# A change to a kernel

A Trainium2 kernel in Tile for eight cores. Each change is traced through the code before it is run; then its result is given, and at the end why.

## The inputs

From the reference program:

~~~python
D_MODEL = 2048
BATCH = 1
SEQ = 256
DEPTH = 2
PLE_DIM = 256
N_EVEN = (DEPTH + 1) // 2
N_ODD = DEPTH // 2
CHUNK = 64
CONV_W = 4
EPS = 1e-6
A_DK = 128
A_WIDTH = D_MODEL // 2
A_HEADS = A_WIDTH // A_DK
A_DV = A_WIDTH // A_HEADS
A_QK = A_HEADS * A_DK
B_WIDTH = D_MODEL // 2
B_BLOCK = 128
B_BLOCKS = B_WIDTH // B_BLOCK
LRU_C = 8.0
C_DK = 128
C_DV = 256
C_WIDTH = D_MODEL
C_HEADS = C_WIDTH // C_DV
C_QK = C_HEADS * C_DK
EVEN_IN = 2 * A_QK + 2 * A_WIDTH + 2 * B_WIDTH
EVEN_MIX = A_WIDTH + B_WIDTH
ODD_IN = 2 * C_QK + 3 * C_WIDTH + 2 * C_HEADS
ODD_MIX = C_WIDTH
kernel_name = "hybrid_hgrn2_rglru_mlstm_trunk"
~~~

The reference program's inputs, by name, type and shape, before any split over the cores:

~~~text
x: bfloat16 [1, 256, 2048]
p: bfloat16 [2, 1, 256, 256]
e_norm: bfloat16 [1, 2048]
e_w_in: bfloat16 [1, 2048, 6144]
a_lb_logits: bfloat16 [2, 1024]
a_norm: bfloat16 [1, 1024]
b_conv_w: bfloat16 [1, 4, 1024]
b_conv_b: bfloat16 [1, 1024]
b_w_r: bfloat16 [1, 8, 128, 128]
b_b_r: bfloat16 [1, 1024]
b_w_i: bfloat16 [1, 8, 128, 128]
b_b_i: bfloat16 [1, 1024]
b_lambda: bfloat16 [1, 1024]
e_w_out: bfloat16 [1, 2048, 2048]
o_norm: bfloat16 [1, 2048]
o_w_in: bfloat16 [1, 2048, 8208]
c_conv_w: bfloat16 [1, 4, 2048]
c_conv_b: bfloat16 [1, 2048]
c_b_i: bfloat16 [1, 8]
c_b_f: bfloat16 [1, 8]
c_norm: bfloat16 [1, 2048]
o_w_out: bfloat16 [1, 2048, 2048]
ple_w: bfloat16 [2, 256, 2048]
ple_norm: bfloat16 [2, 2048]
ple_gate_w: bfloat16 [2, 2048, 2048]
final_norm: bfloat16 [2048]
~~~

## The kernel

This version passes the check below. Parts that the changes do not touch are left out, as marked.

~~~python
import math
import numpy as np
import ml_dtypes
import concourse.bass as bass
from concourse import mybir
from concourse.libnrt import PhysicalAddress, get_dma_mask_from_physical
BF = mybir.dt.bfloat16
F32 = mybir.dt.float32
F16 = mybir.dt.float16
AF = mybir.ActivationFunctionType
OP = mybir.AluOpType
EPS = 1e-6
GRP = [list(range(8))]
def input_shard_spec():
    a = ("core_a", "core_b", "hbm")
    b = ("hbm", "core_a", "core_b")
    return {
        "x": (None, None, "hbm"),
        "e_norm": (None, "hbm"),
        "e_w_in": (None, "hbm", None),
        "a_lb_logits": (None, a),
        "a_norm": (None, a),
# ... lines 23 to 39 left out
    }
def _consts():
    bf = ml_dtypes.bfloat16
    i = np.arange(128)
    ident = np.eye(128, dtype=np.float32)
    s, t = i[:, None], i[None, :]
    masks = [s == t]
    for n in (1, 2, 4, 8, 16, 32, 64):
        masks.append((s // (2 * n) == t // (2 * n)) & ((s // n) % 2 == 0) & ((t // n) % 2 == 1))
    masks = np.stack(masks, 1).astype(bf)
    upper = (s <= t).astype(np.float32)
    cb = np.concatenate([masks.reshape(128, 1024), upper.astype(bf), np.where(s <= t, 0.0, 1e30).astype(bf)], 1)
    return ident.astype(bf), cb
def kernel(tc, ins, outs):
# ... lines 54 to 61 left out
    V, S, G, T = nc.vector, nc.scalar, nc.gpsimd, nc.tensor
    par_v = pidv % 2
    oth_a = (pida + 1) % 2
    pair = pid // 2
    SYNC = mybir.DependencyInfo(mybir.DependencyClass.Sync, mybir.DependencyReason.DATA)
# ... lines 67 to 70 left out
    ):
        cnt = [0]
        phase = {}
        def sb(shape, dt=F32, name=None, keep=False, tag=None):
            cnt[0] += 1
            nm = f"{name or 't'}_{cnt[0]}"
            if tag:
                return ap.tile(shape, dt, name=nm, tag=tag)
            if keep:
                return ap.tile(shape, dt, name=nm)
            size = math.prod(shape[1:]) * (4 if dt == F32 else 2)
            size = -(-size // 256) * 256
            j = phase.get(size, 0)
            phase[size] = j + 1
            return ap.tile(shape, dt, name=nm, tag=f"s{size}_{j}")
        def psum(bank, dt=F32):
            cnt[0] += 1
            return pp.tile([128, 512 if dt == F32 else 1024], dt, name=f"ps_{cnt[0]}", tag=f"b{bank}")
        def mm(o, l, r, st, sp):
            return T.matmul(o, l, r, start=st, stop=sp, skip_group_check=True)
        loads = []
        def load(dst, src, parts=1):
            n = dst.shape[1] // parts
            for i in range(parts):
                sl = slice(i * n, (i + 1) * n)
                d = nc.sync.dma_start(out=dst[:, sl], in_=src[:, sl])
                if len(loads) >= DEPTH:
                    tc.add_manual_dep(d.ins, loads[-DEPTH].ins.name, SYNC, reason="few loads ahead of an exchange")
                loads.append(d)
        def table(name):
            S.preload_act_table_set(name)
        DEPTH = 3
        LNEXP, TANH = "natural_log_exp_and_others", "exp_and_others"
        bR = lambda r: (r % 2) * 4 + r // 2
        ident = wp.tile([128, 128], BF, name="ident")
        nc.scalar.dma_start(out=ident[:], in_=ident_d[:, :])
        xn = wp.tile([128, 2, 1024], BF, name="xn", tag="xn")
        for h in range(2):
            nc.sync.dma_start(out=xn[:, h, :], in_=ins["x"][0, h * 128:(h + 1) * 128, :])
        rr = lambda n: n.rearrange("o (r c) -> (o r) c", c=128)
        rows_a = wp.tile([8, 128], BF, name="rows_a")
        rows_b = wp.tile([11, 128], BF, name="rows_b")
        rows_c = wp.tile([16, 128], BF, name="rows_c")
# ... lines 114 to 121 left out
        rowt = wp.tile([1, 514], BF, name="rowt")
        ew = ins["e_w_in"][0].rearrange("(k p) c -> p k c", p=128)
        we = {}
        masks = wp.tile([128, 10, 128], BF, name="masks")
        wri = wp.tile([128, 2, 128], BF, name="wri")
        for nm, gi in (("f", 1), ("q", 0), ("xb", 4), ("i", 2), ("za", 3), ("zb", 5)):
            wi = len(we)
            if wi % 2 == 0:
                wpair = wp.tile([128, 2, 8, 256], BF, name=f"we_{wi}", tag=f"wr{wi // 2}")
# ... lines 131 to 137 left out
        xc_nat = wp.tile([128, 2, 256], BF, name="xc_nat")
        ple = wp.tile([128, 2, 2, 2, 256], BF, name="ple", tag="xn")
# ... lines 140 to 143 left out
        weo = wp.tile([128, 16, 256], BF, name="weo", tag="weo")
# ... lines 145 to 161 left out
        wg = [wp.tile([128, 16, 256], BF, name="wg0")]
        load(wg[0][:], kp(ins["ple_gate_w"][0]), 4)
        ow = kp(ins["o_w_in"][0])
        wkq = wp.tile([128, 16, 256], BF, name="wkq")
        load(wkq[:], ow[:, :, bass.ds(par * 1024 + pair * 256, 256)], 4)
        wv = wp.tile([128, 16, 272], BF, name="wv")
        wog = wp.tile([128, 16, 256], BF, name="wog")
        wz = wp.tile([128, 16, 256], BF, name="wz", tag="wr0")
        woo = wp.tile([128, 16, 256], BF, name="woo", tag="wr1")
        wg.append(wp.tile([128, 16, 256], BF, name="wg1", tag="wr2"))
# ... lines 172 to 177 left out
        ev_x = wp.tile([128, 2], F32, name="ev_x")
        ev_u = {nm: wp.tile([128, 256], F16, name=f"ev_u{nm}") for nm in we}
        ev_kq = wp.tile([128, 259], F16, name="ev_kq")
        ev_y = [wp.tile([128, 8, 2, 128], F16, name=f"ev_y{h}") for h in range(2)]
        ev_h1 = [wp.tile([128, 8, 2, 128], BF, name=f"ev_h1{h}") for h in range(2)]
        ev_h2 = [wp.tile([128, 8, 2, 128], BF, name=f"ev_h2{h}") for h in range(2)]
        ev_y2 = [wp.tile([128, 8, 2, 128], F16, name=f"ev_y2{h}") for h in range(2)]
        ev_h3 = [wp.tile([128, 8, 2, 128], BF, name=f"ev_h3{h}") for h in range(2)]
        ev_f = [wp.tile([128, 8, 258], BF, name=f"ev_f{h}") for h in range(2)]
        ev_ple = wp.tile([8, 512], F32, name="ev_ple")
        ev_ss = wp.tile([8, 256], F32, name="ev_ss")
# ... lines 189 to 195 left out
        slot = {r.name: cc.sems[i] for i, r in enumerate(recvs)}
        def gather(dst, src, pat):
            sem = slot[dst.name]
            inc = cc.remote_dma_broadcast_einops(dst[:], src, remote_sem=sem, repeat=pat)
            cc.wait_inc(sem, inc, acquire=[dst[:]])
        def swap(buf, dst, src):
            sem = slot[buf.name]
            for arm in tc.SwitchCoreId([mybir.EngineType.Pool], n=128):
                me = arm.pa.phys
                pa = PhysicalAddress.from_phys(me ^ 1)
                mask = get_dma_mask_from_physical(me, me ^ 1)
                cc.remote_dma(dst, src, remote_sem=sem, pid=pa.pnc, routing_id=pa.rid, dma_engine_mask=mask)
            cc.wait_inc(sem, bin(mask).count("1"), acquire=[buf[:]])
        table(LNEXP)
        ones_w = wp.tile([128, 512], BF, name="ones_w")
        V.memset(ones_w[:], 1.0)
        ones_bf = ones_w[:, 0:128]
        def warm(n, bank):
            t = psum(bank)
            for _ in range(n):
                mm(t[:], ones_bf, ones_w[:], True, True)
        ones_f = wp.tile([128, 128], F32, name="ones_f")
        V.memset(ones_f[:], 1.0)
        def const_col(val, p=128):
            t = wp.tile([p, 1], F32, name=f"cc{cnt[0]}")
            cnt[0] += 1
            V.memset(t[:], val)
            return t
# ... lines 224 to 228 left out
        lna_c = const_col(2.0 * lnalpha + math.log(EPS))
        ssx = sb([128, 2], F32, "ssx")
        hT = sb([128, 8, 256], F16, "hT")
        sqk = hT[:].rearrange("p k t -> p (k t)")[:, 0:1024]
        sqj = hT[:].rearrange("p k t -> p (k t)")[:, 1024:2048]
        identf = wp.tile([128, 128], F32, name="identf")
        enc = wp.tile([128, 8], F32, name="enc")
        V.tensor_copy(identf[:], ident[:])
        V.tensor_tensor_reduce(sqk, xn[:, 0, :], xn[:, 0, :], 1.0, 0.0, OP.mult, OP.add, ssx[:, 0:1])
        S.activation(sqj, xn[:, 1, :], AF.Square, accum_out=ssx[:, 1:2])
        swap(ev_x, ev_x[:], ssx[:])
        warm(8, 0)
        tps = []
        for h in range(2):
            tp = psum(5 + h, BF)
            for j in range(8):
                T.transpose(tp[:, j * 128:(j + 1) * 128], xn[:, h, j * 128:(j + 1) * 128], ident[:])
            tps.append(tp)
            if h == 0:
                pca = psum(4, BF)
                T.transpose(pca[:, 0:8], rows_a[:, :], ident[0:8, 0:8])
                V.tensor_scalar(out=enc[:], in0=pca[:, 0:8], scalar1=1.0 / 16, scalar2=None, op0=OP.mult)
        warm(4, 0)
        for h in range(2):
            V.tensor_tensor(
                out=hT[:, :, h * 128:(h + 1) * 128], in0=tps[h][:].rearrange("p (k t) -> p k t", k=8),
                in1=enc[:].unsqueeze(2).to_broadcast([128, 8, 128]), op=OP.mult)
        rsx = sb([128, 2], F32, "rsx")
        V.tensor_add(rsx[:], ssx[:], ev_x[:])
        S.activation(rsx[:], rsx[:], AF.Ln, scale=1.0 / 2048, bias=eps_c[:])
        S.activation(rsx[:], rsx[:], AF.Exp, scale=-0.5, bias=ln16_c[:])
        drs = sb([128, 2, 128], F32, "drs")
        for h in range(2):
            V.tensor_scalar(out=drs[:, h, :], in0=identf[:], scalar1=rsx[:, h:h + 1], scalar2=None, op0=OP.mult)
        def s1_mm(nm, p, a):
            for k in range(8):
                mm(p[:, a * 256:(a + 1) * 256], we[nm][:, k, a * 128:(a + 1) * 128], hT[:, k, :], k == 0, k == 7)
        def s1_send(nm, p):
            snd = sb([128, 256], F16, "snd")
            S.activation(snd[:], p[:, bass.ds(oth_a * 256, 256)], AF.Copy)
            swap(ev_u[nm], ev_u[nm][:], snd[:])
        def s1_sum(nm, p, out, tmp=None):
            us = out if tmp is None else tmp
            V.tensor_add(us, p[:, bass.ds(par_v * 256, 256)], ev_u[nm][:])
            V.tensor_mul(out, us, rsxb[:])
        f_ps = psum(0)
# ... lines 275 to 284 left out
        pcol = wp.tile([128, 11], F32, name="pcol")
        V.tensor_copy(pcol[:], pcb[:, 0:11])
        col = lambda i: pcol[:, i:i + 1]
        prm = wp.tile([128, 16], F32, name="prm")
# ... lines 289 to 294 left out
        V.tensor_scalar(out=prm[:, 8:9], in0=col(10), scalar1=-1.0, scalar2=0.0, op0=OP.mult, op1=OP.max)
        V.tensor_scalar(out=prm[:, 11:13], in0=pcol[:, 8:10], scalar1=0.5, scalar2=None, op0=OP.mult)
        V.tensor_scalar(out=prm[:, 13:14], in0=col(2), scalar1=0.5, scalar2=None, op0=OP.mult)
        hb_r, hb_i, anh = prm[:, 11:12], prm[:, 12:13], prm[:, 13:14]
        def mkdiag(cols, base, nm):
            d = wp.tile([128, 4, 128], BF, name=f"diag_{nm}")
            for j in range(4):
                V.tensor_scalar(out=d[:, j, :], in0=ident[:], scalar1=cols[:, base + j:base + j + 1], scalar2=None, op0=OP.mult)
            return d
        diag_b = mkdiag(pcol, 3, "b")
        V.tensor_add(prm[:, 8:9], prm[:, 8:9], prm[:, 7:8])
        V.tensor_scalar(out=prm[:, 9:10], in0=prm[:, 8:9], scalar1=4.0, scalar2=None, op0=OP.mult)
        V.tensor_scalar(out=prm[:, 10:11], in0=prm[:, 8:9], scalar1=-4.0, scalar2=None, op0=OP.mult)
        sp4, nsp4 = prm[:, 9:10], prm[:, 10:11]
        xbp = sb([128, 259], F16, "xbp")
        V.memset(xbp[:, 0:3], 0.0)
        q_ps = psum(1)
        s1_mm("q", q_ps, 0)
        s1_mm("q", q_ps, 1)
        s1_send("q", q_ps)
        uf = sb([128, 256], F32, "uf")
        s1_sum("f", f_ps, uf[:])
        thf = sb([128, 256], F32, "thf", tag="thA")
        S.activation(thf[:], uf[:], AF.Tanh, scale=0.5)
        V.tensor_scalar(out=prm[:, 2:3], in0=prm[:, 1:2], scalar1=-0.25, scalar2=0.25, op0=OP.mult, op1=OP.add)
        V.tensor_scalar(out=prm[:, 3:4], in0=prm[:, 1:2], scalar1=0.25, scalar2=0.75, op0=OP.mult, op1=OP.add)
        V.tensor_scalar(out=prm[:, 4:5], in0=prm[:, 1:2], scalar1=0.25, scalar2=-0.25, op0=OP.mult, op1=OP.add)
        c1, c0, nc1 = prm[:, 2:3], prm[:, 3:4], prm[:, 4:5]
        x_ps = psum(2)
        s1_mm("xb", x_ps, 0)
        s1_mm("xb", x_ps, 1)
        s1_send("xb", x_ps)
        F = [sb([128, 256], F32, "fg")]
        V.tensor_scalar(out=F[0][:], in0=thf[:], scalar1=c1, scalar2=c0, op0=OP.mult, op1=OP.add)
        K = [sb([128, 256], F16, "K0")]
        V.tensor_scalar(out=K[0][:], in0=thf[:], scalar1=nc1, scalar2=c1, op0=OP.mult, op1=OP.add)
        uq = sb([128, 256], F32, "uq")
        s1_sum("q", q_ps, uq[:])
        thq = sb([128, 256], F32, "thq", tag="thB")
        S.activation(thq[:], uq[:], AF.Tanh, scale=0.5)
        def view(t, n):
            return t[:].rearrange("p (b two n) -> p b two n", two=2, n=n)
        def halves(i):
            n = 1 << i
            Fv = F[i][:].rearrange("p (b two) -> p b two", two=2)
            nb = 128 // n
            return n, nb, Fv, Fv[:, :, 0:1].to_broadcast([128, nb, n]), Fv[:, :, 1:2].to_broadcast([128, nb, n])
        def k_level(i):
            n, nb, Fv, bq, bk = halves(i)
            K.append(sb([128, 256], F16, "K"))
            S.activation(view(K[-1], n)[:, :, 1, :], view(K[i], n)[:, :, 1, :], AF.Copy)
            V.tensor_mul(view(K[-1], n)[:, :, 0, :], view(K[i], n)[:, :, 0, :], bk)
            F.append(sb([128, nb], F32, "F2"))
            V.tensor_mul(F[-1][:].unsqueeze(2), Fv[:, :, 0:1], Fv[:, :, 1:2])
        def q_level(i):
            n, nb, Fv, bq, bk = halves(i)
            Q.append(sb([128, 256], F16, "Q"))
            S.activation(view(Q[-1], n)[:, :, 0, :], view(Q[i], n)[:, :, 0, :], AF.Copy)
            V.tensor_mul(view(Q[-1], n)[:, :, 1, :], view(Q[i], n)[:, :, 1, :], bq)
        def score(l, q):
            for h in range(2):
                hs = slice(h * 128, (h + 1) * 128)
                mm(at_ps[h, l // 4][:, (l % 4) * 128:(l % 4 + 1) * 128], K[max(l - 1, 0)][:, hs], q[:, hs], True, True)
        k_level(0)
        Q0 = sb([128, 256], F16, "Q0")
        V.scalar_tensor_tensor(out=Q0[:], in0=thq[:], scalar=1.0, in1=uq[:], op0=OP.add, op1=OP.mult)
        Q = [sb([128, 256], F16, "Q1")]
        V.tensor_mul(Q[0][:], Q0[:], F[0][:])
        at_ps = {(h, b): psum(4 + 2 * h + b) for h in range(2) for b in range(2)}
        v_ps = psum(3)
        v3 = v_ps[:].rearrange("p (h f) -> p h f", h=2)
        for h in range(2):
            for k in range(8):
                mm(v_ps[:, h * 256:(h + 1) * 256], hT[:, k, h * 128:(h + 1) * 128], we["i"][:, k, :], k == 0, k == 7)
        k_level(1)
        q_level(0)
        sndv = sb([128, 2, 128], F16, "snd")
        S.activation(sndv[:], v3[:, :, bass.ds(oth_a * 128, 128)], AF.Copy)
        swap(ev_u["i"], ev_u["i"][:], sndv[:].rearrange("p h f -> p (h f)"))
        s1_sum("xb", x_ps, xbp[:, 3:259], sb([128, 256], F32, "uxb")[:])
        k_level(2)
        q_level(1)
        za_ps = psum(0)
        s1_mm("za", za_ps, 0)
        score(0, Q0)
        score(1, Q[0])
        cv_ps = psum(2)
        for j in range(4):
            mm(cv_ps[:, 0:256], diag_b[:, j, :], xbp[:, j:j + 256], j == 0, j == 3)
        xc = sb([128, 256], F16, "xc")
        S.activation(xc[:], cv_ps[:, 0:256], AF.Identity, bias=col(7))
        s1_mm("za", za_ps, 1)
        s1_send("za", za_ps)
        k_level(3)
        q_level(2)
        score(2, Q[1])
        score(3, Q[2])
        zb_ps = psum(1)
        s1_mm("zb", zb_ps, 0)
        mm(cv_ps[:, 256:512], wri[:, 0, :], xc[:], True, True)
        mm(cv_ps[:, 0:256], wri[:, 1, :], xc[:], True, True)
        thr = sb([128, 256], F32, "thr")
        S.activation(thr[:], cv_ps[:, 256:512], AF.Tanh, scale=0.5, bias=hb_r)
        k_level(4)
        q_level(3)
        thi = sb([128, 256], F32, "thi")
        S.activation(thi[:], cv_ps[:, 0:256], AF.Tanh, scale=0.5, bias=hb_i)
        k_level(5)
        q_level(4)
        aa = sb([128, 256], F32, "aa")
        S.activation(aa[:], thr[:], AF.Exp, scale=nsp4, bias=nsp4)
        vs = sb([128, 2, 128], F32, "vs")
        V.tensor_add(vs[:], v3[:, :, bass.ds(par_v * 128, 128)], ev_u["i"][:].rearrange("p (h f) -> p h f", h=2))
        v_bf = sb([128, 2, 128], F16, "v_bf")
        for h in range(2):
            V.tensor_scalar(out=v_bf[:, h, :], in0=vs[:, h, :], scalar1=rsx[:, h:h + 1], scalar2=None, op0=OP.mult)
        score(4, Q[3])
        score(5, Q[4])
        s1_mm("zb", zb_ps, 1)
        s1_send("zb", zb_ps)
        thc = sb([128, 256], F32, "thc")
        S.activation(thc[:], thr[:], AF.Tanh, scale=sp4, bias=sp4)
        k_level(6)
        q_level(5)
        q_level(6)
        a2 = sb([128, 256], F32, "a2")
        S.activation(a2[:], aa[:], AF.Square)
        score(6, Q[5])
        score(7, Q[6])
        am = {}
        def masked(h, b):
            am[h, b] = sb([128, 4, 128], F16, "am")
            V.tensor_mul(am[h, b][:], at_ps[h, b][:].rearrange("p (l t) -> p l t", l=4), masks[:, 4 * b:4 * b + 4, :])
        uza = sb([128, 256], F32, "uza")
        s1_sum("za", za_ps, uza[:])
        thza = sb([128, 256], F32, "thza", tag="thA")
        S.activation(thza[:], uza[:], AF.Tanh, scale=0.5)
        table(LNEXP)
        masked(0, 0)
        mu = thc
        V.scalar_tensor_tensor(out=mu[:], in0=a2[:], scalar=1.0, in1=thc[:], op0=OP.add, op1=OP.mult)
        V.tensor_scalar(out=mu[:], in0=mu[:], scalar1=1e-18, scalar2=None, op0=OP.max)
        S.activation(mu[:], mu[:], AF.Ln)
        S.activation(mu[:], mu[:], AF.Exp, scale=0.5, bias=lnh_c[:])
        masked(1, 0)
        masked(0, 1)
        masked(1, 1)
        o_ps = psum(3)
        mm(o_ps[:, 256:384], K[7][:, 0:128], Q[7][:, 128:256], True, True)
        ax = sb([128, 128], F16, "ax")
        S.activation(ax[:], o_ps[:, 256:384], AF.Copy)
        for h in range(2):
            hs = slice(h * 128, (h + 1) * 128)
            for l in range(8):
                mm(o_ps[:, hs], v_bf[:, h, :], am[h, l // 4][:, l % 4, :], l == 0, (h == 0 and l == 7))
            if h == 1:
                mm(o_ps[:, hs], v_bf[:, 0, :], ax[:], False, True)
        gx = sb([128, 256], F32, "gx")
        V.scalar_tensor_tensor(out=gx[:], in0=thi[:], scalar=1.0, in1=xc[:], op0=OP.add, op1=OP.mult)
        V.tensor_mul(gx[:], gx[:], mu[:])
        hh = sb([128, 256], F32, "hh")
        V.tensor_tensor_scan(hh[:], aa[:], gx[:], 0.0, OP.mult, OP.add)
        gza = sb([128, 256], F32, "gza")
        V.scalar_tensor_tensor(out=gza[:], in0=thza[:], scalar=1.0, in1=uza[:], op0=OP.add, op1=OP.mult)
        uzb = sb([128, 256], F32, "uzb")
        s1_sum("zb", zb_ps, uzb[:])
        szb = sb([128, 256], F32, "szb", tag="thB")
        V.tensor_scalar(out=szb[:], in0=uzb[:], scalar1=-80.0, scalar2=None, op0=OP.max)
        S.activation(szb[:], szb[:], AF.Exp, scale=-1.0)
        S.activation(szb[:], szb[:], AF.Ln, bias=1.0)
        S.activation(szb[:], szb[:], AF.Exp, scale=-1.0)
        sqo = sb([128, 256], BF, "sqo")
        ms_ps = psum(0)
        rso = sb([128, 256], F32, "rso")
        S.activation(sqo[:], o_ps[:, 0:256], AF.Square)
        mm(ms_ps[:, 0:256], ones_bf, sqo[:], True, True)
        S.activation(rso[:], ms_ps[:, 0:256], AF.Ln, scale=1.0 / 128, bias=eps4_c[:])
        S.activation(rso[:], rso[:], AF.Exp, scale=-0.5)
        V.tensor_mul(hh[:], hh[:], uzb[:])
        V.tensor_mul(gza[:], o_ps[:, 0:256], gza[:])
        ysend = [sb([128, 2, 128], F16, "ysend") for _ in range(2)]
# ... lines 476 to 483 left out
        pc2 = wp.tile([128, 16], F32, name="pc2")
# ... lines 485 to 487 left out
        rbc = wp.tile([128, 514], F32, name="rbc")
# ... lines 489 to 492 left out
        pn1_b, fn_b, cbi, cbf = rbc[:, 0:256], rbc[:, 256:512], rbc[:, 512:513], rbc[:, 513:514]
        prm2 = wp.tile([128, 8], F32, name="prm2")
        V.tensor_scalar(out=prm2[:, 0:2], in0=pc2[:, 4:6], scalar1=0.5, scalar2=None, op0=OP.mult)
        V.tensor_scalar(out=prm2[:, 2:4], in0=pc2[:, 2:4], scalar1=0.5, scalar2=None, op0=OP.mult)
        V.tensor_scalar(out=prm2[:, 4:6], in0=pc2[:, 14:16], scalar1=0.5, scalar2=None, op0=OP.mult)
        onorm = pc2[:, 0:2].unsqueeze(2).to_broadcast([128, 2, 128])
        xT = sb([128, 2, 2, 128], F32, "xT", keep=True)
# ... lines 500 to 513 left out
        pl = [sb([128, 2, 256], F32, "pl", keep=True) for _ in range(2)]
        ssrow = sb([1, 512], F32, "ssrow")
        for d in range(2):
# ... lines 517 to 526 left out
            if d == 0:
                S.activation(sq[:], pl[d][:], AF.Square)
                for a in range(2):
                    mm(r_p[0:1, 0:256], ones_w[:, 0:1], sq[:, a, :], a == 0, a == 1)
            else:
                sc = sb([128, 2], F32, "sc")
                for a in range(2):
                    S.activation(sq[:, a, :], pl[d][:, a, :], AF.Square, accum_out=sc[:, a:a + 1])
                    mm(r_p[0:1, a * 128:(a + 1) * 128], sc[:, a:a + 1], identf[:], True, True)
            V.tensor_copy(ssrow[:, d * 256:(d + 1) * 256], r_p[0:1, 0:256])
        gather(ev_ple, ssrow[:], "R p f -> S (R p) f")
        rs_p = psum(5)
        mm(rs_p[:, 0:256], ones_f[0:8, :], ev_ple[:, 0:256], True, True)
        rs0 = sb([128, 256], F32, "rs0")
        S.activation(rs0[:], rs_p[:, 0:256], AF.Ln, scale=1.0 / 2048, bias=eps_c[:])
        S.activation(rs0[:], rs0[:], AF.Exp, scale=-0.5)
        rs_c = psum(6)
        for h in range(2):
            mm(rs_c[:, h:h + 1], ev_ple[:, 256 + h * 128:256 + (h + 1) * 128], ones_f[0:8, 0:1], True, True)
        rs1 = sb([128, 2], F32, "rs1", keep=True)
        S.activation(rs1[:], rs_c[:, 0:2], AF.Ln, scale=1.0 / 2048, bias=eps_c[:])
        S.activation(rs1[:], rs1[:], AF.Exp, scale=-0.5)
        table(TANH)
        plg = sb([128, 2, 256], F32, "plg")
        for a in range(2):
            V.scalar_tensor_tensor(out=pl[0][:, a, :], in0=pl[0][:, a, :], scalar=prm2[:, a:a + 1], in1=rs0[:], op0=OP.mult, op1=OP.mult)
            V.tensor_scalar(out=plg[:, a, :], in0=pl[0][:, a, :], scalar1=pc2[:, a:a + 1], scalar2=None, op0=OP.mult)
        h1 = [sb([128, 2, 128], F32, "h1", keep=True) for _ in range(2)]
        h1g = [sb([128, 2, 128], F32, "h1g") for _ in range(2)]
        h1b = [sb([128, 2, 128], BF, "h1b") for _ in range(2)]
        for h in range(2):
            p = psum(h)
            for c in range(2):
                for k in range(16):
                    mm(p[:, c * 128:(c + 1) * 128], weo[:, k, c * 128:(c + 1) * 128], ev_y[h][:, k % 8, k // 8, :], k == 0, k == 15)
            p3 = p[:, 0:256].rearrange("p (c t) -> p c t", c=2)
            V.tensor_add(h1b[h][:], p3, xT[:, :, h, :])
            gather(ev_h1[h], h1b[h][:], "R p a t -> S p R a t")
            V.tensor_add(h1[h][:], p3, xT[:, :, h, :])
            V.tensor_tensor(out=h1g[h][:], in0=h1[h][:], in1=onorm, op=OP.mult)
        diag_k = {0: mkdiag(pc2, 6, "own"), 1: mkdiag(pc2, 10, "recv")}
        for a in range(2):
            V.tensor_scalar(out=pl[1][:, a, :], in0=pl[1][:, a, :], scalar1=rs1[:, a:a + 1], scalar2=0.5, op0=OP.mult, op1=OP.mult)
            V.tensor_mul(pl[1][:, a, :], pl[1][:, a, :], pn1_b)
        h2 = [sb([128, 2, 128], F32, "h2", keep=True) for _ in range(2)]
        h2b = [sb([128, 2, 128], BF, "h2b") for _ in range(2)]
        ss2_p = psum(4)
        for h in range(2):
            hs = slice(h * 128, (h + 1) * 128)
            p = psum(2 + h)
            for c in range(2):
                for k in range(16):
                    mm(p[:, c * 128:(c + 1) * 128], wg[0][:, 2 * bR(k // 2) + k % 2, c * 128:(c + 1) * 128], ev_h1[h][:, k // 2, k % 2, :], k == 0, k == 15)
            th = sb([128, 2, 128], F32, "thg")
            S.activation(th[:], p[:, 0:256].rearrange("p (c t) -> p c t", c=2), AF.Tanh, scale=0.5)
            tg = sb([128, 2, 128], F32, "tg")
            V.scalar_tensor_tensor(out=tg[:], in0=th[:], scalar=1.0, in1=plg[:, :, hs], op0=OP.add, op1=OP.mult)
            V.tensor_add(h2b[h][:], tg[:], h1g[h][:])
            gather(ev_h2[h], h2b[h][:], "R p a t -> S p R a t")
            V.scalar_tensor_tensor(out=h2[h][:], in0=th[:], scalar=1.0, in1=pl[0][:, :, hs], op0=OP.add, op1=OP.mult)
            V.tensor_add(h2[h][:], h2[h][:], h1[h][:])
            sq = sb([128, 2, 128], BF, "sq2")
            S.activation(sq[:], h2[h][:], AF.Square)
            for c in range(2):
                mm(ss2_p[0:1, hs], ones_w[:, 0:1], sq[:, c, :], c == 0, c == 1)
        ss2 = sb([1, 256], F32, "ss2")
        V.tensor_copy(ss2[:], ss2_p[0:1, 0:256])
        table(LNEXP)
        gather(ev_ss, ss2[:], "R p f -> S (R p) f")
        phase.clear()
        kt = [(r, a, 2 * bR(r) + a) for r in range(8) for a in range(2)]
        def s4(w, c0_, c1_, o, h):
            for i, (r, a, k) in enumerate(kt):
                mm(o, w[:, k, c0_:c1_], ev_h2[h][:, r, a, :], i == 0, i == 15)
        kq_ps = psum(0)
        for h in range(2):
            for a in range(2):
                s4(wkq, a * 128, (a + 1) * 128, kq_ps[:, a * 256 + h * 128:a * 256 + (h + 1) * 128], h)
        rsb_p = psum(5)
        mm(rsb_p[:, 0:256], ones_f[0:8, :], ev_ss[:, :], True, True)
        for h in range(2):
            mm(rsb_p[:, 256 + h:257 + h], ev_ss[:, h * 128:(h + 1) * 128], ones_f[0:8, 0:1], True, True)
        rsb = sb([128, 258], F32, "rsb", keep=True)
        S.activation(rsb[:], rsb_p[:, 0:258], AF.Ln, scale=1.0 / 2048, bias=eps_c[:])
        S.activation(rsb[:], rsb[:], AF.Exp, scale=-0.5)
        rsc = lambda h: rsb[:, 256 + h:257 + h]
        kqs = sb([128, 256], F16, "kqs")
# ... lines 614 to 627 left out
        kq = sb([128, 512], F16, "kq")
        def conv(s, src):
            for j in range(4):
                mm(kqc_ps[:, s * 256:(s + 1) * 256], diag_k[s][:, j, :], src[:, j:j + 256], j == 0, j == 3)
        def conv_out(s):
            t1 = sb([128, 256], F32, "t1")
            S.activation(t1[:], kqc_ps[:, s * 256:(s + 1) * 256], AF.Tanh, scale=0.5, bias=prm2[:, 4 + s:5 + s])
            t2 = sb([128, 256], F32, "t2")
            V.tensor_scalar(out=t2[:], in0=kqc_ps[:, s * 256:(s + 1) * 256], scalar1=pc2[:, 14 + s:15 + s], scalar2=None, op0=OP.add)
            dst = oth_v if s == 0 else par_v
            V.scalar_tensor_tensor(out=kq[:, bass.ds(dst * 256, 256)], in0=t1[:], scalar=1.0, in1=t2[:], op0=OP.add, op1=OP.mult)
# ... lines 639 to 654 left out
        V.tensor_scalar(out=gcol[:, 1, :], in0=gcol[:, 1, :], scalar1=0.0, scalar2=None, op0=OP.min)
# ... lines 656 to 685 left out
        V.scalar_tensor_tensor(out=w0[:, 0:128], in0=M_r[:, 0:128], scalar=acol[:, 0:1], in1=mb, op0=OP.subtract, op1=OP.max)
        V.tensor_scalar(out=w0[:, 128:256], in0=M_r[:, 128:256], scalar1=acol[:, 0:1], scalar2=0.0, op0=OP.subtract, op1=OP.max)
        V.scalar_tensor_tensor(out=w1[:], in0=M_r[:, 128:256], scalar=acol[:, 1:2], in1=mb, op0=OP.subtract, op1=OP.max)
# ... lines 689 to 702 left out
        V.tensor_scalar(out=m_r[:], in0=m_r[:], scalar1=-24.0, scalar2=None, op0=OP.max)
# ... lines 704 to 707 left out
        V.tensor_tensor(out=os_[:], in0=og_ps[:].rearrange("p (a t) -> p a t", a=2), in1=rsb2, op=OP.mult)
# ... lines 709 to 729 left out
        D = sb([128, 256], F32, "D")
# ... lines 731 to 733 left out
        gg = sb([128, 2, 256], F32, "gg")
        def z_in(h):
            hs = slice(h * 128, (h + 1) * 128)
            V.tensor_tensor(out=zs[:, :, hs], in0=z3[:, :, hs], in1=rsb[:, hs].unsqueeze(1).to_broadcast([128, 2, 128]), op=OP.mult)
            V.tensor_scalar(out=sz[:, :, hs], in0=zs[:, :, hs], scalar1=-80.0, scalar2=None, op0=OP.max)
        def z_sig(h):
            hs = slice(h * 128, (h + 1) * 128)
            S.activation(sz[:, :, hs], sz[:, :, hs], AF.Exp, scale=-1.0)
            S.activation(sz[:, :, hs], sz[:, :, hs], AF.Ln, bias=1.0)
            S.activation(sz[:, :, hs], sz[:, :, hs], AF.Exp, scale=-1.0)
        z_in(0)
        V.tensor_tensor(out=gg[:], in0=n3, in1=os_[:], op=OP.mult)
# ... lines 746 to 750 left out
        y2s = [sb([128, 2, 128], F16, "y2s") for _ in range(2)]
        def y_out(h):
            hs = slice(h * 128, (h + 1) * 128)
            V.tensor_mul(gg[:, :, hs], gg[:, :, hs], zs[:, :, hs])
            V.tensor_tensor(out=gg[:, :, hs], in0=gg[:, :, hs], in1=D[:, hs].unsqueeze(1).to_broadcast([128, 2, 128]), op=OP.mult)
            V.tensor_mul(y2s[h][:], gg[:, :, hs], sz[:, :, hs])
            gather(ev_y2[h], y2s[h][:], "R p a t -> S p R a t")
# ... lines 758 to 760 left out
        y_out(1)
        table(TANH)
        warm(10, 0)
        phase.clear()
        h3 = [sb([128, 2, 128], F32, "h3", keep=True) for _ in range(2)]
        h3b = [sb([128, 2, 128], BF, "h3b") for _ in range(2)]
        h3n = [sb([128, 256], F32, "h3n", keep=True) for _ in range(2)]
        for h in range(2):
            p = psum(h)
            for c in range(2):
                for k in range(16):
                    mm(p[:, c * 128:(c + 1) * 128], woo[:, k, c * 128:(c + 1) * 128], ev_y2[h][:, k // 2, k % 2, :], k == 0, k == 15)
            p3 = p[:, 0:256].rearrange("p (c t) -> p c t", c=2)
            V.tensor_add(h3b[h][:], p3, h2[h][:])
            gather(ev_h3[h], h3b[h][:], "R p a t -> S p R a t")
            V.tensor_add(h3[h][:], p3, h2[h][:])
            tp = psum(2 + h)
            for c in range(2):
                T.transpose(tp[:, c * 128:(c + 1) * 128], h3[h][:, c, :], identf[:])
            V.tensor_copy(h3n[h][:], tp[:, 0:256])
        for h in range(2):
            p = psum(4 + h)
            for i, (r, a, k) in enumerate(kt):
                mm(p[:, 0:256], ev_h3[h][:, r, a, :], wg[1][:, k, :], i == 0, i == 15)
            th = sb([128, 256], F32, "thg1")
            S.activation(th[:], p[:, 0:256], AF.Tanh, scale=0.5)
# ... lines 787 to 798 left out
        fin2 = wp.tile([128, 2, 8, 256], BF, name="fin2", tag="weo")
# ... lines 800 to 812 left out
~~~

## The check

Each version is built for the chip and then run in the instruction-level simulator with its race detector on. The run must end, and the outputs must be finite and agree with the reference within bounds. A version can fail by a data race, a semaphore race, a deadlock, NaN or inf, wrong values, a read of memory that it has not written, or a refusal by the build. The simulator fills memory that was never written with NaN and refuses most reads of bytes that still belong to an earlier tile. Tile gives a tile its slot at its first write; tiles of one tag take their slots in the order in which the code first writes them, while other ready work may be reordered; a deadlock over slots is found when the kernel is built.

## Change 1, to the kernel above

~~~diff
--- before.py
+++ after.py
@@ -99,7 +99,7 @@
                 loads.append(d)
         def table(name):
             S.preload_act_table_set(name)
-        DEPTH = 3
+        DEPTH = 2
         LNEXP, TANH = "natural_log_exp_and_others", "exp_and_others"
         bR = lambda r: (r % 2) * 4 + r // 2
         ident = wp.tile([128, 128], BF, name="ident")
@@ -229,26 +229,23 @@
         lna_c = const_col(2.0 * lnalpha + math.log(EPS))
         ssx = sb([128, 2], F32, "ssx")
         hT = sb([128, 8, 256], F16, "hT")
-        sqk = hT[:].rearrange("p k t -> p (k t)")[:, 0:1024]
-        sqj = hT[:].rearrange("p k t -> p (k t)")[:, 1024:2048]
+        sqj = sb([128, 1024], F16, "sqj")
         identf = wp.tile([128, 128], F32, name="identf")
         enc = wp.tile([128, 8], F32, name="enc")
         V.tensor_copy(identf[:], ident[:])
-        V.tensor_tensor_reduce(sqk, xn[:, 0, :], xn[:, 0, :], 1.0, 0.0, OP.mult, OP.add, ssx[:, 0:1])
-        S.activation(sqj, xn[:, 1, :], AF.Square, accum_out=ssx[:, 1:2])
+        for h in range(2):
+            S.activation(sqj[:], xn[:, h, :], AF.Square, accum_out=ssx[:, h:h + 1])
         swap(ev_x, ev_x[:], ssx[:])
-        warm(8, 0)
-        tps = []
-        for h in range(2):
-            tp = psum(5 + h, BF)
+        warm(4, 0)
+        tps = [psum(5, BF), psum(6, BF)]
+        pca = psum(4, BF)
+        for h in range(2):
             for j in range(8):
-                T.transpose(tp[:, j * 128:(j + 1) * 128], xn[:, h, j * 128:(j + 1) * 128], ident[:])
-            tps.append(tp)
+                T.transpose(tps[h][:, j * 128:(j + 1) * 128], xn[:, h, j * 128:(j + 1) * 128], ident[:])
             if h == 0:
-                pca = psum(4, BF)
                 T.transpose(pca[:, 0:8], rows_a[:, :], ident[0:8, 0:8])
                 V.tensor_scalar(out=enc[:], in0=pca[:, 0:8], scalar1=1.0 / 16, scalar2=None, op0=OP.mult)
-        warm(4, 0)
+        warm(2, 0)
         for h in range(2):
             V.tensor_tensor(
                 out=hT[:, :, h * 128:(h + 1) * 128], in0=tps[h][:].rearrange("p (k t) -> p k t", k=8),
@@ -308,30 +305,6 @@
         sp4, nsp4 = prm[:, 9:10], prm[:, 10:11]
         xbp = sb([128, 259], F16, "xbp")
         V.memset(xbp[:, 0:3], 0.0)
-        q_ps = psum(1)
-        s1_mm("q", q_ps, 0)
-        s1_mm("q", q_ps, 1)
-        s1_send("q", q_ps)
-        uf = sb([128, 256], F32, "uf")
-        s1_sum("f", f_ps, uf[:])
-        thf = sb([128, 256], F32, "thf", tag="thA")
-        S.activation(thf[:], uf[:], AF.Tanh, scale=0.5)
-        V.tensor_scalar(out=prm[:, 2:3], in0=prm[:, 1:2], scalar1=-0.25, scalar2=0.25, op0=OP.mult, op1=OP.add)
-        V.tensor_scalar(out=prm[:, 3:4], in0=prm[:, 1:2], scalar1=0.25, scalar2=0.75, op0=OP.mult, op1=OP.add)
-        V.tensor_scalar(out=prm[:, 4:5], in0=prm[:, 1:2], scalar1=0.25, scalar2=-0.25, op0=OP.mult, op1=OP.add)
-        c1, c0, nc1 = prm[:, 2:3], prm[:, 3:4], prm[:, 4:5]
-        x_ps = psum(2)
-        s1_mm("xb", x_ps, 0)
-        s1_mm("xb", x_ps, 1)
-        s1_send("xb", x_ps)
-        F = [sb([128, 256], F32, "fg")]
-        V.tensor_scalar(out=F[0][:], in0=thf[:], scalar1=c1, scalar2=c0, op0=OP.mult, op1=OP.add)
-        K = [sb([128, 256], F16, "K0")]
-        V.tensor_scalar(out=K[0][:], in0=thf[:], scalar1=nc1, scalar2=c1, op0=OP.mult, op1=OP.add)
-        uq = sb([128, 256], F32, "uq")
-        s1_sum("q", q_ps, uq[:])
-        thq = sb([128, 256], F32, "thq", tag="thB")
-        S.activation(thq[:], uq[:], AF.Tanh, scale=0.5)
         def view(t, n):
             return t[:].rearrange("p (b two n) -> p b two n", two=2, n=n)
         def halves(i):
@@ -355,92 +328,116 @@
             for h in range(2):
                 hs = slice(h * 128, (h + 1) * 128)
                 mm(at_ps[h, l // 4][:, (l % 4) * 128:(l % 4 + 1) * 128], K[max(l - 1, 0)][:, hs], q[:, hs], True, True)
+        q_ps = psum(1)
+        s1_mm("q", q_ps, 0)
+        s1_mm("q", q_ps, 1)
+        uf = sb([128, 256], F32, "uf")
+        s1_sum("f", f_ps, uf[:])
+        thf = sb([128, 256], F32, "thf", tag="thA")
+        S.activation(thf[:], uf[:], AF.Tanh, scale=0.5)
+        s1_send("q", q_ps)
+        V.tensor_scalar(out=prm[:, 2:3], in0=prm[:, 1:2], scalar1=-0.25, scalar2=0.25, op0=OP.mult, op1=OP.add)
+        V.tensor_scalar(out=prm[:, 3:4], in0=prm[:, 1:2], scalar1=0.25, scalar2=0.75, op0=OP.mult, op1=OP.add)
+        V.tensor_scalar(out=prm[:, 4:5], in0=prm[:, 1:2], scalar1=0.25, scalar2=-0.25, op0=OP.mult, op1=OP.add)
+        c1, c0, nc1 = prm[:, 2:3], prm[:, 3:4], prm[:, 4:5]
+        F = [sb([128, 256], F32, "fg")]
+        K = [sb([128, 256], F16, "K0")]
+        V.tensor_scalar(out=K[0][:], in0=thf[:], scalar1=nc1, scalar2=c1, op0=OP.mult, op1=OP.add)
+        V.tensor_scalar(out=F[0][:], in0=thf[:], scalar1=c1, scalar2=c0, op0=OP.mult, op1=OP.add)
         k_level(0)
+        k_level(1)
+        x_ps = psum(2)
+        s1_mm("xb", x_ps, 0)
+        s1_mm("xb", x_ps, 1)
+        uq = sb([128, 256], F32, "uq")
+        s1_sum("q", q_ps, uq[:])
+        thq = sb([128, 256], F32, "thq", tag="thB")
+        S.activation(thq[:], uq[:], AF.Tanh, scale=0.5)
+        s1_send("xb", x_ps)
+        k_level(2)
         Q0 = sb([128, 256], F16, "Q0")
         V.scalar_tensor_tensor(out=Q0[:], in0=thq[:], scalar=1.0, in1=uq[:], op0=OP.add, op1=OP.mult)
         Q = [sb([128, 256], F16, "Q1")]
         V.tensor_mul(Q[0][:], Q0[:], F[0][:])
         at_ps = {(h, b): psum(4 + 2 * h + b) for h in range(2) for b in range(2)}
+        q_level(0)
+        k_level(3)
+        q_level(1)
         v_ps = psum(3)
         v3 = v_ps[:].rearrange("p (h f) -> p h f", h=2)
         for h in range(2):
             for k in range(8):
                 mm(v_ps[:, h * 256:(h + 1) * 256], hT[:, k, h * 128:(h + 1) * 128], we["i"][:, k, :], k == 0, k == 7)
-        k_level(1)
-        q_level(0)
+        k_level(4)
+        q_level(2)
+        s1_sum("xb", x_ps, xbp[:, 3:259], sb([128, 256], F32, "uxb")[:])
         sndv = sb([128, 2, 128], F16, "snd")
         S.activation(sndv[:], v3[:, :, bass.ds(oth_a * 128, 128)], AF.Copy)
         swap(ev_u["i"], ev_u["i"][:], sndv[:].rearrange("p h f -> p (h f)"))
-        s1_sum("xb", x_ps, xbp[:, 3:259], sb([128, 256], F32, "uxb")[:])
-        k_level(2)
-        q_level(1)
+        k_level(5)
+        q_level(3)
+        k_level(6)
+        q_level(4)
+        q_level(5)
         za_ps = psum(0)
         s1_mm("za", za_ps, 0)
-        score(0, Q0)
-        score(1, Q[0])
         cv_ps = psum(2)
         for j in range(4):
             mm(cv_ps[:, 0:256], diag_b[:, j, :], xbp[:, j:j + 256], j == 0, j == 3)
         xc = sb([128, 256], F16, "xc")
         S.activation(xc[:], cv_ps[:, 0:256], AF.Identity, bias=col(7))
+        q_level(6)
+        score(0, Q0)
+        score(1, Q[0])
+        score(2, Q[1])
         s1_mm("za", za_ps, 1)
         s1_send("za", za_ps)
-        k_level(3)
-        q_level(2)
-        score(2, Q[1])
+        mm(cv_ps[:, 256:512], wri[:, 0, :], xc[:], True, True)
+        mm(cv_ps[:, 0:256], wri[:, 1, :], xc[:], True, True)
         score(3, Q[2])
+        score(4, Q[3])
+        thr = sb([128, 256], F32, "thr")
+        S.activation(thr[:], cv_ps[:, 256:512], AF.Tanh, scale=0.5, bias=hb_r)
+        thi = sb([128, 256], F32, "thi")
+        S.activation(thi[:], cv_ps[:, 0:256], AF.Tanh, scale=0.5, bias=hb_i)
         zb_ps = psum(1)
         s1_mm("zb", zb_ps, 0)
-        mm(cv_ps[:, 256:512], wri[:, 0, :], xc[:], True, True)
-        mm(cv_ps[:, 0:256], wri[:, 1, :], xc[:], True, True)
-        thr = sb([128, 256], F32, "thr")
-        S.activation(thr[:], cv_ps[:, 256:512], AF.Tanh, scale=0.5, bias=hb_r)
-        k_level(4)
-        q_level(3)
-        thi = sb([128, 256], F32, "thi")
-        S.activation(thi[:], cv_ps[:, 0:256], AF.Tanh, scale=0.5, bias=hb_i)
-        k_level(5)
-        q_level(4)
+        score(5, Q[4])
+        score(6, Q[5])
         aa = sb([128, 256], F32, "aa")
         S.activation(aa[:], thr[:], AF.Exp, scale=nsp4, bias=nsp4)
-        vs = sb([128, 2, 128], F32, "vs")
-        V.tensor_add(vs[:], v3[:, :, bass.ds(par_v * 128, 128)], ev_u["i"][:].rearrange("p (h f) -> p h f", h=2))
-        v_bf = sb([128, 2, 128], F16, "v_bf")
-        for h in range(2):
-            V.tensor_scalar(out=v_bf[:, h, :], in0=vs[:, h, :], scalar1=rsx[:, h:h + 1], scalar2=None, op0=OP.mult)
-        score(4, Q[3])
-        score(5, Q[4])
-        s1_mm("zb", zb_ps, 1)
-        s1_send("zb", zb_ps)
         thc = sb([128, 256], F32, "thc")
         S.activation(thc[:], thr[:], AF.Tanh, scale=sp4, bias=sp4)
-        k_level(6)
-        q_level(5)
-        q_level(6)
-        a2 = sb([128, 256], F32, "a2")
-        S.activation(a2[:], aa[:], AF.Square)
-        score(6, Q[5])
-        score(7, Q[6])
         am = {}
         def masked(h, b):
             am[h, b] = sb([128, 4, 128], F16, "am")
             V.tensor_mul(am[h, b][:], at_ps[h, b][:].rearrange("p (l t) -> p l t", l=4), masks[:, 4 * b:4 * b + 4, :])
+        vs = sb([128, 2, 128], F32, "vs")
+        V.tensor_add(vs[:], v3[:, :, bass.ds(par_v * 128, 128)], ev_u["i"][:].rearrange("p (h f) -> p h f", h=2))
+        v_bf = sb([128, 2, 128], F16, "v_bf")
+        for h in range(2):
+            V.tensor_scalar(out=v_bf[:, h, :], in0=vs[:, h, :], scalar1=rsx[:, h:h + 1], scalar2=None, op0=OP.mult)
+        masked(0, 0)
         uza = sb([128, 256], F32, "uza")
         s1_sum("za", za_ps, uza[:])
         thza = sb([128, 256], F32, "thza", tag="thA")
         S.activation(thza[:], uza[:], AF.Tanh, scale=0.5)
+        a2 = sb([128, 256], F32, "a2")
+        S.activation(a2[:], aa[:], AF.Square)
+        s1_mm("zb", zb_ps, 1)
+        s1_send("zb", zb_ps)
         table(LNEXP)
-        masked(0, 0)
+        score(7, Q[6])
+        o_ps = psum(3)
+        mm(o_ps[:, 256:384], K[7][:, 0:128], Q[7][:, 128:256], True, True)
         mu = thc
         V.scalar_tensor_tensor(out=mu[:], in0=a2[:], scalar=1.0, in1=thc[:], op0=OP.add, op1=OP.mult)
         V.tensor_scalar(out=mu[:], in0=mu[:], scalar1=1e-18, scalar2=None, op0=OP.max)
         S.activation(mu[:], mu[:], AF.Ln)
         S.activation(mu[:], mu[:], AF.Exp, scale=0.5, bias=lnh_c[:])
+        masked(0, 1)
         masked(1, 0)
-        masked(0, 1)
         masked(1, 1)
-        o_ps = psum(3)
-        mm(o_ps[:, 256:384], K[7][:, 0:128], Q[7][:, 128:256], True, True)
         ax = sb([128, 128], F16, "ax")
         S.activation(ax[:], o_ps[:, 256:384], AF.Copy)
         for h in range(2):
@@ -449,6 +446,13 @@
                 mm(o_ps[:, hs], v_bf[:, h, :], am[h, l // 4][:, l % 4, :], l == 0, (h == 0 and l == 7))
             if h == 1:
                 mm(o_ps[:, hs], v_bf[:, 0, :], ax[:], False, True)
+        uzb = sb([128, 256], F32, "uzb")
+        s1_sum("zb", zb_ps, uzb[:])
+        szb = sb([128, 256], F32, "szb", tag="thB")
+        V.tensor_scalar(out=szb[:], in0=uzb[:], scalar1=-80.0, scalar2=None, op0=OP.max)
+        S.activation(szb[:], szb[:], AF.Exp, scale=-1.0)
+        S.activation(szb[:], szb[:], AF.Ln, bias=1.0)
+        S.activation(szb[:], szb[:], AF.Exp, scale=-1.0)
         gx = sb([128, 256], F32, "gx")
         V.scalar_tensor_tensor(out=gx[:], in0=thi[:], scalar=1.0, in1=xc[:], op0=OP.add, op1=OP.mult)
         V.tensor_mul(gx[:], gx[:], mu[:])
@@ -456,13 +460,6 @@
         V.tensor_tensor_scan(hh[:], aa[:], gx[:], 0.0, OP.mult, OP.add)
         gza = sb([128, 256], F32, "gza")
         V.scalar_tensor_tensor(out=gza[:], in0=thza[:], scalar=1.0, in1=uza[:], op0=OP.add, op1=OP.mult)
-        uzb = sb([128, 256], F32, "uzb")
-        s1_sum("zb", zb_ps, uzb[:])
-        szb = sb([128, 256], F32, "szb", tag="thB")
-        V.tensor_scalar(out=szb[:], in0=uzb[:], scalar1=-80.0, scalar2=None, op0=OP.max)
-        S.activation(szb[:], szb[:], AF.Exp, scale=-1.0)
-        S.activation(szb[:], szb[:], AF.Ln, bias=1.0)
-        S.activation(szb[:], szb[:], AF.Exp, scale=-1.0)
         sqo = sb([128, 256], BF, "sqo")
         ms_ps = psum(0)
         rso = sb([128, 256], F32, "rso")
@@ -535,6 +532,17 @@
                     mm(r_p[0:1, a * 128:(a + 1) * 128], sc[:, a:a + 1], identf[:], True, True)
             V.tensor_copy(ssrow[:, d * 256:(d + 1) * 256], r_p[0:1, 0:256])
         gather(ev_ple, ssrow[:], "R p f -> S (R p) f")
+        h1 = [sb([128, 2, 128], F32, "h1", keep=True) for _ in range(2)]
+        h1g = [sb([128, 2, 128], F32, "h1g") for _ in range(2)]
+        h1b = [sb([128, 2, 128], BF, "h1b") for _ in range(2)]
+        p2 = [psum(0), psum(1)]
+        for h in range(2):
+            for c in range(2):
+                for k in range(16):
+                    mm(p2[h][:, c * 128:(c + 1) * 128], weo[:, k, c * 128:(c + 1) * 128], ev_y[h][:, k % 8, k // 8, :], k == 0, k == 15)
+            p3 = p2[h][:, 0:256].rearrange("p (c t) -> p c t", c=2)
+            V.tensor_add(h1b[h][:], p3, xT[:, :, h, :])
+            gather(ev_h1[h], h1b[h][:], "R p a t -> S p R a t")
         rs_p = psum(5)
         mm(rs_p[:, 0:256], ones_f[0:8, :], ev_ple[:, 0:256], True, True)
         rs0 = sb([128, 256], F32, "rs0")
@@ -551,57 +559,54 @@
         for a in range(2):
             V.scalar_tensor_tensor(out=pl[0][:, a, :], in0=pl[0][:, a, :], scalar=prm2[:, a:a + 1], in1=rs0[:], op0=OP.mult, op1=OP.mult)
             V.tensor_scalar(out=plg[:, a, :], in0=pl[0][:, a, :], scalar1=pc2[:, a:a + 1], scalar2=None, op0=OP.mult)
-        h1 = [sb([128, 2, 128], F32, "h1", keep=True) for _ in range(2)]
-        h1g = [sb([128, 2, 128], F32, "h1g") for _ in range(2)]
-        h1b = [sb([128, 2, 128], BF, "h1b") for _ in range(2)]
-        for h in range(2):
-            p = psum(h)
-            for c in range(2):
-                for k in range(16):
-                    mm(p[:, c * 128:(c + 1) * 128], weo[:, k, c * 128:(c + 1) * 128], ev_y[h][:, k % 8, k // 8, :], k == 0, k == 15)
-            p3 = p[:, 0:256].rearrange("p (c t) -> p c t", c=2)
-            V.tensor_add(h1b[h][:], p3, xT[:, :, h, :])
-            gather(ev_h1[h], h1b[h][:], "R p a t -> S p R a t")
-            V.tensor_add(h1[h][:], p3, xT[:, :, h, :])
+        for h in range(2):
+            V.tensor_add(h1[h][:], p2[h][:, 0:256].rearrange("p (c t) -> p c t", c=2), xT[:, :, h, :])
             V.tensor_tensor(out=h1g[h][:], in0=h1[h][:], in1=onorm, op=OP.mult)
-        diag_k = {0: mkdiag(pc2, 6, "own"), 1: mkdiag(pc2, 10, "recv")}
-        for a in range(2):
-            V.tensor_scalar(out=pl[1][:, a, :], in0=pl[1][:, a, :], scalar1=rs1[:, a:a + 1], scalar2=0.5, op0=OP.mult, op1=OP.mult)
-            V.tensor_mul(pl[1][:, a, :], pl[1][:, a, :], pn1_b)
         h2 = [sb([128, 2, 128], F32, "h2", keep=True) for _ in range(2)]
         h2b = [sb([128, 2, 128], BF, "h2b") for _ in range(2)]
         ss2_p = psum(4)
-        for h in range(2):
-            hs = slice(h * 128, (h + 1) * 128)
-            p = psum(2 + h)
+        p4 = [psum(2), psum(3)]
+        sq2 = [sb([128, 2, 128], BF, "sq2") for _ in range(2)]
+        for h in range(2):
             for c in range(2):
                 for k in range(16):
-                    mm(p[:, c * 128:(c + 1) * 128], wg[0][:, 2 * bR(k // 2) + k % 2, c * 128:(c + 1) * 128], ev_h1[h][:, k // 2, k % 2, :], k == 0, k == 15)
+                    mm(p4[h][:, c * 128:(c + 1) * 128], wg[0][:, 2 * bR(k // 2) + k % 2, c * 128:(c + 1) * 128], ev_h1[h][:, k // 2, k % 2, :], k == 0, k == 15)
+        def ss_row(h):
+            for c in range(2):
+                mm(ss2_p[0:1, h * 128:(h + 1) * 128], ones_w[:, 0:1], sq2[h][:, c, :], c == 0, c == 1)
+        for h in range(2):
+            hs = slice(h * 128, (h + 1) * 128)
             th = sb([128, 2, 128], F32, "thg")
-            S.activation(th[:], p[:, 0:256].rearrange("p (c t) -> p c t", c=2), AF.Tanh, scale=0.5)
+            S.activation(th[:], p4[h][:, 0:256].rearrange("p (c t) -> p c t", c=2), AF.Tanh, scale=0.5)
             tg = sb([128, 2, 128], F32, "tg")
             V.scalar_tensor_tensor(out=tg[:], in0=th[:], scalar=1.0, in1=plg[:, :, hs], op0=OP.add, op1=OP.mult)
             V.tensor_add(h2b[h][:], tg[:], h1g[h][:])
             gather(ev_h2[h], h2b[h][:], "R p a t -> S p R a t")
             V.scalar_tensor_tensor(out=h2[h][:], in0=th[:], scalar=1.0, in1=pl[0][:, :, hs], op0=OP.add, op1=OP.mult)
             V.tensor_add(h2[h][:], h2[h][:], h1[h][:])
-            sq = sb([128, 2, 128], BF, "sq2")
-            S.activation(sq[:], h2[h][:], AF.Square)
-            for c in range(2):
-                mm(ss2_p[0:1, hs], ones_w[:, 0:1], sq[:, c, :], c == 0, c == 1)
-        ss2 = sb([1, 256], F32, "ss2")
-        V.tensor_copy(ss2[:], ss2_p[0:1, 0:256])
-        table(LNEXP)
-        gather(ev_ss, ss2[:], "R p f -> S (R p) f")
+            S.activation(sq2[h][:], h2[h][:], AF.Square)
+            if h == 0:
+                ss_row(0)
         phase.clear()
         kt = [(r, a, 2 * bR(r) + a) for r in range(8) for a in range(2)]
         def s4(w, c0_, c1_, o, h):
             for i, (r, a, k) in enumerate(kt):
                 mm(o, w[:, k, c0_:c1_], ev_h2[h][:, r, a, :], i == 0, i == 15)
         kq_ps = psum(0)
+        ss2 = sb([1, 256], F32, "ss2")
+        warm(4, 1)
         for h in range(2):
             for a in range(2):
                 s4(wkq, a * 128, (a + 1) * 128, kq_ps[:, a * 256 + h * 128:a * 256 + (h + 1) * 128], h)
+                if h == 0 and a == 0:
+                    ss_row(1)
+                    V.tensor_copy(ss2[:], ss2_p[0:1, 0:256])
+                    table(LNEXP)
+                    gather(ev_ss, ss2[:], "R p f -> S (R p) f")
+        diag_k = {0: mkdiag(pc2, 6, "own"), 1: mkdiag(pc2, 10, "recv")}
+        for a in range(2):
+            V.tensor_scalar(out=pl[1][:, a, :], in0=pl[1][:, a, :], scalar1=rs1[:, a:a + 1], scalar2=0.5, op0=OP.mult, op1=OP.mult)
+            V.tensor_mul(pl[1][:, a, :], pl[1][:, a, :], pn1_b)
         rsb_p = psum(5)
         mm(rsb_p[:, 0:256], ones_f[0:8, :], ev_ss[:, :], True, True)
         for h in range(2):
@@ -765,8 +770,9 @@
         h3 = [sb([128, 2, 128], F32, "h3", keep=True) for _ in range(2)]
         h3b = [sb([128, 2, 128], BF, "h3b") for _ in range(2)]
         h3n = [sb([128, 256], F32, "h3n", keep=True) for _ in range(2)]
-        for h in range(2):
-            p = psum(h)
+        p5 = [psum(0), psum(1)]
+        for h in range(2):
+            p = p5[h]
             for c in range(2):
                 for k in range(16):
                     mm(p[:, c * 128:(c + 1) * 128], woo[:, k, c * 128:(c + 1) * 128], ev_y2[h][:, k // 2, k % 2, :], k == 0, k == 15)
@@ -774,6 +780,7 @@
             V.tensor_add(h3b[h][:], p3, h2[h][:])
             gather(ev_h3[h], h3b[h][:], "R p a t -> S p R a t")
             V.tensor_add(h3[h][:], p3, h2[h][:])
+        for h in range(2):
             tp = psum(2 + h)
             for c in range(2):
                 T.transpose(tp[:, c * 128:(c + 1) * 128], h3[h][:, c, :], identf[:])
~~~

### Trace

1. The hunks in order:
- `DEPTH = 3` becomes 2, used in `loads[-DEPTH]`.
- The norm squares go into a new `sqj` ([128,1024] F16, tag size 2048) instead of into `hT`, both on ScalarE. Warm-ups shrink; `tps` and `pca` (banks 5, 6, 4) are named earlier.
- The `q`/`xb` block moves below the helper definitions.
- The k/q levels, scores, gates and sends are interleaved anew (banks 0-7, tags thA, thB).
- The `uzb`/`szb` block moves before `gx`.
- `h1`, `h1g`, `h1b`, `p2` (banks 0, 1) and the `ev_h1` gathers move before `rs_p`.
- The h2 stage is split: `p4` (banks 2, 3), `sq2`, `ss_row` (bank 4). `ss2` now comes after `phase.clear()`, `warm(4, 1)` is new, and `diag_k` and the `pl[1]` scaling come later.
- The h3 stage is split into two loops with `p5` (banks 0, 1).

2. `DEPTH`. Does the tighter chain close a cycle? Load 0 and load 1 have no edge; load 2 depends on load 0, load 7 on load 5, and the last on the one two before. Every edge points to an earlier load, made by `tc.add_manual_dep(d.ins, loads[-DEPTH].ins.name, ...)`. `wz`, `woo` and `wg1` wait for wr0, wr1 and wr2, whose readers are the `s1_mm` calls and the `v_ps` products. Those need only the `we` loads, which come earlier. No printed reader of `we` needs a load behind `wz`. No cycle closes.

3. `sqj`. Both `S.activation(sqj[:], xn[:, h, :], AF.Square, accum_out=ssx[:, h:h + 1])` write the same scratch on one engine. Tile tracks the write after write, and nobody reads `sqj`. `ssx` columns 0 and 1 are both written before `swap(ev_x, ev_x[:], ssx[:])`. `hT` is now first written by the two `V.tensor_tensor` halves, columns 0-127 and 128-255 for all eight k, so every byte `s1_mm` reads has a writer. Growth is at most one 2048-byte slot; the pool total cannot be formed from the printed lines.

4. Transposes. `tps[0]` is bank 5, `tps[1]` bank 6, `pca` bank 4. VectorE reads `pca` for `enc` while TensorE writes bank 6, a different bank. Slots are taken at first write, so calling `psum` early changes nothing. `warm(2, 0)` uses bank 0 and is never read; `f_ps` follows on the same tag.

5. List indices of the levels. Are all `F`, `K`, `Q` entries present when used?
- `k_level(0)` reads `F[0]`, `K[0]`; both are written just above, after `thf`. It appends `K[1]`, `F[1]`; `k_level(1)` and `(2)` follow.
- `q_level(0)` reads `Q[0]`, `F[0]` and comes after `Q[0]` is made.
- Middle trip: `q_level(3)` reads `F[3]`, made by `k_level(2)`, and `Q[3]`, made by `q_level(2)`.
- Last: `k_level(6)` has n=64 and makes [128,2] from `F[6]` of four columns. `q_level(6)` reads `Q[6]`, made by `q_level(5)`, and makes `Q[7]`.
- `score(7, Q[6])` uses `K[6]`; the ax product uses `K[7]` and `Q[7]`. All exist, and each 128-wide half pair is written by one ScalarE copy and one VectorE product.

6. PSUM tags in that part. A tile that takes a tag before the old tile's last reader in code order could deadlock.
- Bank 0: `f_ps` is read by `s1_sum("f")`, before `za_ps`; `za_ps` is read by `uza` before `ms_ps`.
- Bank 1: `q_ps` is read by `s1_send("q")` and `s1_sum("q")`, before `zb_ps`.
- Bank 2: `x_ps` is read by `s1_send("xb")` and by `s1_sum("xb", ...)`, which stands before `cv_ps`.
- Bank 3: `v_ps` is read by `sndv` and `vs`; `vs` now stands before `o_ps = psum(3)`.
- Banks 4-7: `at_ps` is first written at `score(0, Q0)`.
Each old reader precedes the new writer.

7. Are `masked` and the in-place work placed after their writers? `masked(0, 0)` reads levels 0-3, and `score(3, Q[2])` precedes it; `masked(0, 1)` comes after `score(7, Q[6])`. `cv_ps[:, 0:256]` is overwritten by the `wri` product after `xc` read it, an overlap Tile tracks. thA: `thf` is read by `K[0]`, `F[0]` before `thza`. thB: `thq` is read by `Q0` before `szb`. `mu = thc` is updated after `thc` and `a2`. All in order.

8. Activation sets. The Trainium skill says on the ScalarE page that a function outside the active set gives wrong values without a fault, normally prevented by an inserted load. In the new order `thr`, `thi`, `aa`, `thc`, `thza` precede `table(LNEXP)`; `mu` and `szb` (Ln, Exp) follow it. In the h2 stage Tanh precedes the second `table(LNEXP)`, and the Ln for `rsb` follows. The requests match their users.

9. Exchange order. Swaps in code order: x, the left-out part, q, xb, i, za, zb, as before. Gathers from `ev_ple` to `ev_ss`: `ev_ple`, `ev_h1` twice, `ev_h2` twice, `ev_ss`, as before. Each buffer keeps its own `slot` entry, so no two increments share a new wait. `h1b` needs `p2`, which needs `ev_y` and `weo` and not a later gather, so every core can send.

10. `p2` in banks 0 and 1 stays live across `rs_p` (5) and `rs_c` (6) until `V.tensor_add(h1[h][:], p2[h][:, 0:256]...)`. The next users are `kq_ps = psum(0)` and `warm(4, 1)`, both after that read. `h1g` is written before `h2b` reads it. Closed.

11. Bank 4 and `has_written`. `ss_row(0)` writes columns 0-127 and `ss_row(1)` columns 128-255, each with start at c=0. The PSUM page says a starting matmul clears the bits of the whole bank and the quadrants written, not the data. Row 0 has finished its two products by then, so its data stays and nothing is added later. In bank 0 the four `kq_ps` groups run one after another, so no group is cut; `ss_row(1)`, between the first and the second, writes bank 4.

12. `phase.clear()` now precedes `ss2` and the read of `sq2[1]`. `ss2` is 1024 bytes and takes tag `s1024_0`. Does a pre-clear tile on it have a later access? `th`, `tg`, `h1g` and `rs0` end in the h2 loop, before `V.tensor_copy(ss2[:], ...)`. `sq2[1]` is a 512-byte tile read in `ss_row(1)`; the next new 512-byte tile printed is `kqs`, written after it. `pl`, `rs1`, `h1`, `h2` are `keep`. Lines 614-627 are left out and lie after these reads, so nothing there can precede them.

13. `diag_k` and `pl[1]` are written before `conv`, with `rs1` and `pn1_b` made earlier. In the h3 loops `h3[h]` is written in the first loop and transposed in the second, banks 2+h against `p5` in 0, 1.

14. Forecast: no fault stands. The riskiest access is the read of `sq2[1]` together with the write of `ss2` after `phase.clear()`. It is closed by `ss_row(1)` standing before `V.tensor_copy(ss2[:], ss2_p[0:1, 0:256])` and before any new 512-byte tile. The remaining doubt is left-out code and the SBUF total.

Verdict before the run: it passes the check (chance of passing: 87 in 100).

### Result

The version passed the check.

## Why change 1 passed

A near version read memory that it had not written, or went out of bounds:

~~~text
concourse.bass_interp.WorkerFailure: Worker process crashed during simulation: 1 (exit code 1), 2 (exit code 1), 3 (exit code 1), 4 (exit code 1), 5 (exit code 1), 6 (exit code 1), 7 (exit code 1), 8 (exit code 1)
Worker 1 raised RuntimeError: Attempt to read data for sbuf tensor sq2_130_1712 (id: 152) accessed memory that's potentially conflicting with
- F2_29_764 (line 85, id: 75)
(The other workers' errors are in this exception's `raised`, and on stderr.)
~~~

From that version to this one:

~~~diff
--- before.py
+++ after.py
@@ -575,5 +575,4 @@
             for c in range(2):
                 mm(ss2_p[0:1, h * 128:(h + 1) * 128], ones_w[:, 0:1], sq2[h][:, c, :], c == 0, c == 1)
-        ss_row(0)
         for h in range(2):
             hs = slice(h * 128, (h + 1) * 128)
@@ -587,4 +586,6 @@
             V.tensor_add(h2[h][:], h2[h][:], h1[h][:])
             S.activation(sq2[h][:], h2[h][:], AF.Square)
+            if h == 0:
+                ss_row(0)
         phase.clear()
         kt = [(r, a, 2 * bR(r) + a) for r in range(8) for a in range(2)]
~~~

The easiest place to break was the split h2 stage. `sq2` is made for both h before either tile is written, and `ss_row(h)` reads `sq2[h]` as a matmul operand. In this version `S.activation(sq2[h][:], h2[h][:], AF.Square)` stands directly before `if h == 0: ss_row(0)`. For h = 1, `ss_row(1)` stands in the `s4` loops, after the h2 loop has ended. Both writers therefore come before their readers in code order, and Tile orders the pairs.

The near version called `ss_row(0)` before the loop, so its two matmuls read `sq2[0]` with no earlier writer. Its run stopped at `sq2_130_1712`, whose bytes still conflicted with `F2_29_764`. The message names neither h nor the reader; it is `sq2[0]` read by `ss_row(0)`, since only that call moved and this version, with `ss_row(1)` unchanged, passed. The sizes fit: `sq2` is 256 × 2 = 512 bytes per partition, and of the `F2` tiles only the one from `k_level(0)` is 128 × 4 = 512.

The deciding rule comes from the code's order, the check's text and the message: a tile must be written, in code order, before it is read, and most reads of bytes still belonging to an earlier tile are refused. What the near version would do on the chip was not run.

The trace in hindsight. The decision rested on the ordering steps, above all 11 and 12, which follow `ss_row` and `sq2[1]`. They never name the writer of `sq2[0]`, the read that broke in the near version, so the real risk was only half closed.

Step 6, "`at_ps` is first written at `score(0, Q0)`": that holds for banks 4 and 6 only; banks 5 and 7 are first written at `score(4, Q[3])`, and the order of readers and writers still stands. Step 8, "the second `table(LNEXP)`": it is the third printed call, after the one before `ones_w` and the one after `thza`. Step 12, "`rs0` end in the h2 loop": its last printed reader is the `pl[0]` scaling before that loop; the tag conclusion still stands.

The pass settles the SBUF space and, for the simulator, the doubt about left-out lines.

To carry over. When a loop is split so that tiles are listed first and their reader becomes a helper, find for each call and each index the line that writes that tile, and check that it stands before the call.
